# A change to a kernel

A Trainium2 kernel in raw Bass. Each change is traced through the code before it is run; then its result is given, and at the end why.

## The inputs

From the reference program:

~~~python
D_MODEL = 1024
BATCH = 1
SEQ = 256
DEPTH = 1
CHUNK = 64
CONV_DIM = D_MODEL
CONV_WIDTH = 31
GLA_HEADS = 4
GLA_DK = D_MODEL // 2
GLA_DV = D_MODEL
GLA_HK = GLA_DK // GLA_HEADS
GLA_HV = GLA_DV // GLA_HEADS
GATE_RANK = 16
GATE_TAU = 16.0
N_GROUPS = 8
EXPERTS_PER_GROUP = 8
N_EXPERTS = N_GROUPS * EXPERTS_PER_GROUP
TOP_K = 2
D_EXPERT = D_MODEL // 2
MOE_BLOCK = 128
LN_EPS = 1e-5
RMS_EPS = 1e-6
DEEPNORM_ALPHA = (2.0 * DEPTH) ** 0.25
DEEPNORM_BETA = (8.0 * DEPTH) ** -0.25
IN_SPLITS = (CONV_DIM, CONV_DIM, GLA_DK, GLA_DK, GLA_DV, GLA_DV, GATE_RANK, D_MODEL, D_MODEL)
D_IN_PROJ = sum(IN_SPLITS)
N_BRANCH = 4
BRANCH_W = D_MODEL // N_BRANCH
NEG_BIG = -1e30
LOG_FLOOR = 1e-30
HG_HEADS = 4
HG_DK = 128
HG_DV = BRANCH_W // HG_HEADS
POOL_WINDOWS = (2, 4, 8, 16)
POOL_GROUP = BRANCH_W // len(POOL_WINDOWS)
SA_HEADS = 4
SA_DH = BRANCH_W // SA_HEADS
IDX_HEADS = 8
IDX_DH = 64
TOPK_MAX = 256
Q_BLOCK = 128
N_MEM = 256
MEM_HEADS = 4
N_IN = sum(SPLIT_SIZES)
def setup_inputs(seed=0):
    out = dict(first_inputs(seed))
    for name, value in second_inputs(seed + 1).items():
        if name != "x":
            out[name + "_2"] = value
    return out
def setup_inputs(seed=0):
    import zlib
    import numpy as np
    out = dict(_drawn_inputs(seed))
    spreads = {}
    factors = {'b_in': 2.784,
     'conv_b': 3.034,
     'conv_ln_b': 4.501,
     'b_conv_out': 3.788,
     'b_gate_up': 2.757,
     'gla_norm_g': 2.8,
     'b_router_group': 5.668,
     'b_router_expert': 5.751,
     'norm_mem_2': 4.41}
    for name, (base, spread) in spreads.items():
        noise = np.random.default_rng([zlib.crc32(name.encode()), seed]).standard_normal(out[name].shape)
        drawn = base * np.exp(spread * noise) if base else spread * noise
        out[name] = __import__('jax').numpy.asarray(drawn.astype(out[name].dtype))
    for name, factor in factors.items():
        out[name] = (out[name] * factor).astype(out[name].dtype)
    return out
~~~

## The kernel

This version passes the check below. Parts that the changes do not touch are left out, as marked.

~~~python
from contextlib import ExitStack
import numpy as np
import concourse.bass as bass
from concourse import mybir
F32 = mybir.dt.float32
F32R = mybir.dt.float32r
I32 = mybir.dt.int32
ALU = mybir.AluOpType
ACT = mybir.ActivationFunctionType
AX = mybir.AxisListType.X
P = 128
T = 256
TT = T // P
D = 1024
DT = D // P
CHUNK = 64
NC = T // CHUNK
# ... lines 18 to 20 left out
GDK, GDV, RANK = 512, 1024, 16
NG, EPG, NE = 8, 8, 64
DE = 512
ET = DE // P
SLOTS = 32
# ... lines 26 to 28 left out
HH, HDV = 4, 64
# ... lines 30 to 32 left out
FT = FF // P
# ... lines 34 to 40 left out
ALPHA1 = 2.0 ** 0.25
# ... lines 42 to 51 left out
ROW_SIZES = dict(b_k=512, b_v=1024, b_rt=NG + NE)
CONST_SIZES = dict(ident=P, after=P, before=P, ones=P, j1024=P, j256=P, j64=P, chunk_of=2,
# ... lines 54 to 56 left out
def columns(sizes):
    at, out = 0, {}
    for name, n in sizes.items():
        out[name] = (at, n)
        at += n
    return out, at
VEC, NVEC = columns(VEC_SIZES)
ROW, NROW = columns(ROW_SIZES)
STAT, NSTAT = columns(STAT_SIZES)
ROW_SD = dict(ln1=0, ln2=TT, pre=2 * TT, post=3 * TT, ffn=4 * TT, last=5 * TT)
CON, NCON = columns(CONST_SIZES)
# ... lines 68 to 99 left out
class Banks:
    def __init__(self, sem, name):
        self.full = [sem(f"{name}_full{b}") for b in range(8)]
        self.free = [sem(f"{name}_free{b}") for b in range(8)]
        self.uses, self.place, self.turn = [0] * 8, {}, 0
    def take(self, pe, group):
        b = self.turn % 8
        self.turn += 1
        if self.uses[b]:
            pe.wait_ge(self.free[b], self.uses[b])
        self.uses[b] += 1
        self.place[group] = (b, self.uses[b])
        return b
    def wait_full(self, eng, group):
        b, n = self.place[group]
        eng.wait_ge(self.full[b], n)
        return b
# ... lines 117 to 121 left out
class Ring:
    def __init__(self, sem, name, slabs, places):
        self.slabs, self.places, self.last_group = slabs, dict(zip(slabs, places)), {}
        self.landed = {s: sem(f"{name}_landed{s}") for s in sorted(set(places))}
        self.count, self.before, last = {}, {}, {}
        for s, place in zip(slabs, places):
            self.before[s] = last.get(place)
            before = self.count[last[place]] if place in last else 0
            self.count[s] = before + 16 * (2 if s.startswith("br") else 0 if s == "a0" else 1)
            last[place] = s
    def wait_landed(self, pe, slab):
        pe.wait_ge(self.landed[self.slot(slab)], self.count[slab])
        return self.slot(slab)
    def slot(self, slab):
        return self.places[slab]
    def load(self, sp, banks, slab, dst, src):
        self.wait_free(sp, banks, slab)
        sp.dma_start(dst, src).then_inc(self.landed[self.slot(slab)], 16)
    def wait_free(self, sp, banks, slab):
        if self.before[slab]:
            banks.wait_full(sp, self.last_group[self.before[slab]])
class Line:
    def __init__(self, eng):
        self.eng, self.count = eng, {}
    def done(self, ins, sem):
        ins.then_inc(sem, 1)
        self.count[sem.name] = self.count.get(sem.name, 0) + 1
        self.eng.wait_ge(sem, self.count[sem.name])
    def read(self, ins, banks, group):
        ins.then_inc(banks.free_of(group), 1)
# ... lines 152 to 157 left out
IN_SLABS = ["g0", "a1", "g1", "k", "v0", "v1", "q", "r0", "r1", "ga0", "ga1", "gb0", "gb1"]
# ... lines 159 to 164 left out
class Chip:
    def __init__(self, nc, ctx, d):
        self.nc, self.ctx, self.d = nc, ctx, d
        self.names, self.lines = {}, {}
        sb = lambda name, cols, dt=F32: ctx.enter_context(nc.sbuf_tensor(name, [P, cols], dt))
        with nc.sbuf_tensor("shared", [P, SHARED_COLS], F32) as self.shared:
            pass
        self.parts_of = sb("parts", SHARED_COLS, F32R)
        with nc.sbuf_tensor("ring", [P, RING2 * SLOT_COLS], F32) as self.ring:
            pass
        self.ring_parts = [sb(f"ring_parts{i}", SLOT_COLS, F32R) for i in range(RING2)]
        self.arena = sb("arena", 4 * 2048)
        self.con = sb("con", NCON)
        self.vec = sb("vec", NVEC)
        self.wf = sb("wf", DT * RANK)
        self.small = sb("small", GH * NC + GH)
        with nc.sbuf_tensor("rowbuf", [P, DT * T], F32) as self.rowbuf:
            pass
        self.rowbuf_parts = sb("rowbuf_parts", DT * T, F32R)
        self.stats = sb("stats", NSTAT)
        self.rounds_int = sb("rounds_int", 1, I32)
        self.psum = ctx.enter_context(nc.psum_tensor("psum", [P, 8, 512], F32))
        self.banks1 = self.banks2 = Banks(self.sem, "bank")
        self.ring1 = Ring(self.sem, "ring1", SLABS1, [(RING1_FIRST + i) % RING2 for i in range(len(SLABS1))])
        self.ring2 = Ring(self.sem, "ring2", SLABS2, PLACES2)
        self.ring2.before["ff1"] = "gate2_1"
    def sem(self, name):
        if name not in self.names:
            self.names[name] = self.ctx.enter_context(self.nc.semaphore(name))
        return self.names[name]
    def line(self, name, eng):
        return self.lines.setdefault(name, Line(eng))
    def A(self, slot, cols=2048, at=0):
        if slot >= 4:
            a = (slot - 4) * 2048 + at
            return self.shared[:, a:a + cols]
        return self.arena[:, slot * 2048 + at:slot * 2048 + at + cols]
    def parts(self, slot, cols=2048, at=0):
        a = (slot - 4) * 2048 + at
        return self.parts_of[:, a:a + cols]
# ... lines 205 to 209 left out
    def tiles(self, slot, n, w=T, at=0):
        return self.A(slot, n * w, at).rearrange("p (k t) -> p k t", k=n)
# ... lines 212 to 217 left out
    def v(self, name, i=0, n=1):
        a = VEC[name][0] + i
        return self.vec[:, a:a + n]
    def row(self, name, at=0, n=None):
        a, m = ROW[name]
        return self.rowbuf[32:33, a + at:a + at + (m if n is None else n)]
# ... lines 224 to 226 left out
    def gain(self, name):
        place = dict(b_out=(self.arena, 2 * 2048 + D), ln1_g=(self.arena, 3 * 2048), ln1_b=(self.arena, 3 * 2048 + D),
                     ln2_g=(self.rowbuf, 0), ln2_b=(self.rowbuf, D), n_mix_post=(self.arena, 3 * 2048),
                     n_ffn_pre=(self.arena, 3 * 2048 + D), n_ffn_post=(self.rowbuf, 0))
        buf, at = place[name]
        return buf[:, at:at + D]
    def load_gain(self, sp, name):
        sp.dma_start(self.gain(name), self.d["gains"][GAINS.index(name)]).then_inc(self.sem("gains_in"), 16)
    def wait_gain(self, eng, name):
        eng.wait_ge(self.sem("gains_in"), 16 * (GAINS.index(name) + 1))
    def w_gate_up(self):
        return self.rowbuf[0:RANK + 1, 0:GDK]
    def f_low(self, rows=RANK):
# ... lines 240 to 248 left out
    def slab(self, slot, k=DT):
        return self.ring_cols(slot * SLOT_COLS, SLOT_COLS).rearrange("p (k n) -> p k n", k=k)
def pe_group(K, pe, banks, group, weights, acts, out=(slice(0, P), slice(0, T)), bias=None):
# ... lines 252 to 258 left out
    m.then_inc(banks.full[b], 1)
def keep_clocked(K, pe, banks, group, n):
    b = banks.take(pe, group)
    for _ in range(n):
        m = pe.matmul(K.psum[:, b, 0:T], K.c("ident"), K.con[:, CON["after"][0]:CON["after"][0] + T], start=True, stop=True)
    m.then_inc(banks.full[b], 1)
    pe.drain().then_inc(banks.free[b], 1)
def pe_slab_tiles(K, pe, banks, ring, slab, groups, acts, first=0, last=True):
    w = K.slab(ring.wait_landed(pe, slab))
    for m, group in enumerate(groups):
        c = (first + m) * P
        pe_group(K, pe, banks, group, [w[:, k, c:c + P] for k in range(DT)], [acts[:, k, :] for k in range(DT)])
    if last:
        ring.last_group[slab] = groups[-1]
def pe_mean_by_tile(K, pe, banks, group, x, sem):
# ... lines 274 to 277 left out
    m.then_inc(banks.full[b], 1)
def turn_rows(K, pe, banks, name, rows, t):
    for half in range(2):
# ... lines 281 to 284 left out
        m.then_inc(banks.full[b], 1)
# ... lines 286 to 291 left out
def act_affine(K, line, out, x, gain, shift, wanted, sem):
# ... lines 293 to 296 left out
def dve_centre(K, line, banks, group, x, sem):
    b = banks.wait_full(line.eng, group)
    for m in range(DT):
        ins = line.eng.tensor_tensor(x[:, m, :], x[:, m, :], K.psum[:, b, 0:T], ALU.subtract)
        if m < DT - 1:
            line.done(ins, K.sem(sem))
# ... lines 303 to 305 left out
def three_passes(pe, out, w, x, start, stop):
    pe.matmul(out, w[0], x[0], start=start, stop=False)
    pe.matmul(out, w[0], x[1], start=False, stop=False)
    return pe.matmul(out, w[1], x[0], start=False, stop=stop)
# ... lines 310 to 320 left out
class InSplit:
    SLABS = ["g0", "a1", "g1", "k", "v0", "v1", "q", "r0", "r1", "ga0", "ga1"]
    ROWS = ("k", "v0", "v1")
    BUFS = 3
    def __init__(self, K):
        self.K = K
        self.x = [K.parts(s).rearrange("p (k t) -> p k t", k=DT) for s in (11, 15)]
        self.units = 4 * len(self.SLABS)
    def unit(self, slab):
        return 4 * self.SLABS.index(slab)
    def part(self, n, low):
        k = 2 if self.SLABS[n // 4] in self.ROWS else DT
        return self.K.parts(12 + n % self.BUFS, 1024, 1024 * low).rearrange("p (k n) -> p k n", k=k)
    def source(self, eng, n):
        slab, i = self.SLABS[n // 4], n % 4
        w = self.K.slab(self.K.ring1.wait_landed(eng, slab))
        return w[:, 2 * i:2 * i + 2, :] if slab in self.ROWS else w[:, :, i * P:(i + 1) * P]
    def wait_read(self, eng, n):
        slab, i = self.SLABS[n // 4], n % 4
        if slab not in self.ROWS:
            name = slab[:-1] if slab[-1] in "01" else slab
            self.K.banks1.wait_full(eng, f"{name}{i + (4 if slab[-1] == '1' else 0)}")
        elif i == 3:
            self.K.banks1.wait_full(eng, f"{slab}_{TT - 1}")
        else:
            eng.wait_ge(self.K.sem("rows_read"), 3 * self.ROWS.index(slab) + i + 1)
    def high(self, L, n):
        src = self.source(L.eng, n)
        if n >= self.BUFS:
            self.wait_read(L.eng, n - self.BUFS)
        L.done(L.eng.activation(self.part(n, 0), src, ACT.Copy), self.K.sem("in_high"))
    def low(self, L, n):
        src = self.source(L.eng, n)
        L.eng.wait_ge(self.K.sem("in_high"), n + 1)
        L.done(L.eng.tensor_tensor(self.part(n, 1), src, self.part(n, 0).bitcast(F32), ALU.subtract),
# ... lines 356 to 361 stand in the diff
    tiles = lambda name, a, n: [f"{name}{m}" for m in range(a, a + n)]
    q = K.tiles(5, GH)
    k = K.tiles(5, TT, GDK, GH * T)
    v = K.tiles(6, TT, GDV)
    la = K.tiles(10, TT, GDK)
    kdec = K.tiles(10, TT, GDK, TT * GDK)
    state = K.tiles(2, GH, 256, 1024)
    w = K.first_slab(R)
    for m in range(4):
        pe.wait_ge(S(f"first_in{m}"), 16)
        b = B.take(pe, f"a{m}")
        for j in range(DT):
            if m == 0 and j % 4 == 0:
                pe.wait_ge(S(f"x_in{j // 4}"), 16)
            ins = pe.matmul(K.psum[:, b, 0:T], w[:, m, j, :], x[:, j, :], start=(j == 0), stop=(j == DT - 1))
        ins.then_inc(B.full[b], 1)
    R.last_group["a0"] = "a3"
    split = InSplit(K)
    def slab_tiles(slab, name, a, some=range(4)):
        for m in some:
# ... lines 382 to 384 left out
            for j in range(DT):
                ins = three_passes(pe, K.psum[:, b, 0:T], [split.part(n, i)[:, j, :] for i in range(2)],
                                   [p[:, j, :] for p in split.x], j == 0, j == DT - 1)
            ins.then_inc(B.full[b], 1)
    pe.wait_ge(S("x_low"), DT)
    for slab, name, a in (("g0", "g", 0), ("a1", "a", 4), ("g1", "g", 4)):
# ... lines 391 to 395 left out
    def rows(slab, name, bias):
# ... lines 397 to 400 left out
        for i in range(4):
# ... lines 402 to 404 left out
            for t in range(TT):
                for j in range(2):
                    xt = [p[:, 2 * i + j, t * P:(t + 1) * P] for p in split.x]
                    ins = three_passes(pe, K.psum[:, banks[t], :], xt, [p[:, j, :] for p in w], False, i == 3 and j == 1)
                if i == 3:
                    ins.then_inc(B.full[banks[t]], 1)
            if i < 3:
                ins.then_inc(S("rows_read"), 1)
    row = K.row
# ... lines 414 to 428 left out
    m.then_inc(B.full[b], 1)
    slab_tiles("q", "q", 0)
    pe.wait_ge(S("keys_decayed"), 1)
    for c in range(NC):
        t, r = c // 2, slice(CHUNK * (c % 2), CHUNK * (c % 2) + CHUNK)
        for pair in range(2):
# ... lines 435 to 438 left out
            m.then_inc(B.full[b], 1)
# ... lines 440 to 450 left out
        m.then_inc(B.full[b], 1)
# ... lines 452 to 455 left out
    for t in range(TT):
        for h in range(GH):
            c = t * GH + h
            for i in range(2):
                m = pe.matmul(K.psum[:, b, c:c + 1], sq[:, 2 * h + i, t * P:(t + 1) * P], K.c("j256")[:, 0:1],
                              start=(i == 0), stop=(i == 1))
    m.then_inc(B.full[b], 1)
    slab_tiles("ga0", "ga", 0, range(2, 4))
    pe.wait_ge(S("o_rstd"), 1)
    for pair in range(2):
        b = B.take(pe, f"o_rstd{pair}")
        for h in (2 * pair, 2 * pair + 1):
            for t in range(TT):
                c = 256 * (h % 2) + t * P
                m = pe.matmul(K.psum[:, b, c:c + P], K.stat("o_rstd", t * GH + h).to_broadcast([P, P]), K.c("ident"),
# ... lines 471 to 478 stand in the diff
    y = K.tiles(7, DT)
    pe_slab_tiles(K, pe, B, R, "go0", tiles("go", 0, 4), y)
    pe.wait_ge(S("gla_conv"), GLA_CONV["conv_sum"])
    conv, squares = K.tiles(3, DT), K.tiles(1, DT)
    pe_group(K, pe, B, "conv_mean", [K.c("j1024")] * DT, [conv[:, j, :] for j in range(DT)])
    pe_slab_tiles(K, pe, B, R, "go1", tiles("go", 4, 2), y, last=False)
    pe.wait_ge(S("conv_squares"), 1)
    pe_group(K, pe, B, "conv_var", [K.c("j1024")] * DT, [squares[:, j, :] for j in range(DT)])
    pe_slab_tiles(K, pe, B, R, "go1", tiles("go", 6, 2), y, first=2)
    pe.wait_ge(S("mem_squares"), 1)
# ... lines 489 to 514 stand in the diff
        if t:
            keep_clocked(K, pe, B, "clocked0", 5)
        pe.wait_ge(S("x1"), t + 1)
        turn_rows(K, pe, B, "turn_x", K.tiles(1, TT, D), t)
        b = B.take(pe, f"logits{t}")
        o = K.psum[:, b, 0:NG + NE]
        for k in range(DT):
            if k % 4 == 0:
                B.wait_read(pe, f"turn_x{t}_{k // 4}")
            pe.matmul(o, V.x[:, k, t * P:(t + 1) * P], V.w_router[:, k, :], start=(k == 0), stop=False)
        pe.matmul(o, K.con[32:33, CON["ones"][0]:CON["ones"][0] + P], K.row("b_rt"), start=False, stop=True)\
          .then_inc(B.full[b], 1)
def block1_act(K, act):
    B, S, L = K.banks1, K.sem, K.line("act", act)
    ps = K.psum
    sg = K.tiles(4, DT)
    def evac(group, out, func, bias=0.0, scale=1.0, rows=slice(0, P), cols=slice(0, T)):
        b = B.wait_full(act, group)
        L.read(act.activation(out, ps[rows, b, cols], func, bias=bias, scale=scale), B, group)
    split, x = InSplit(K), K.tiles(0, DT)
    for m in range(DT):
        if m % 4 == 0:
            act.wait_ge(S(f"x_in{m // 4}"), 16)
        L.done(act.activation(split.x[0][:, m, :], x[:, m, :], ACT.Copy), S("x_high"))
# ... lines 539 to 547 left out
        L.done(act.activation(flat, flat, ACT.Exp, scale=-1.0), S("soft_steps"))
        L.done(act.activation(flat, flat, ACT.Ln, bias=1.0), S("soft"))
    def outputs(slab, i):
        if slab in ("g0", "g1"):
# ... lines 552 to 555 left out
        elif slab == "k":
            if i == 0:
                act.wait_ge(S("ones_row"), 1)
                evac("f", K.f_low(), ACT.Identity, bias=K.vec[0:RANK, VEC["b_f"][0]:VEC["b_f"][0] + 1],
                     rows=slice(0, RANK))
# ... lines 561 to 567 left out
        elif slab in ("v0", "v1"):
# ... lines 569 to 574 left out
        elif slab in ("r0", "r1"):
            m = i + 4 * int(slab[1])
            evac(f"r{m}", K.tiles(7, DT)[:, m, :], ACT.Silu, bias=K.v("b_r", m))
        elif slab in ("ga0", "ga1"):
# ... lines 579 to 585 left out
    for n in range(split.units + split.BUFS):
        if n < split.units:
            split.high(L, n)
        done = n - split.BUFS
        if done < 0:
            continue
        slab, i = InSplit.SLABS[done // 4], done % 4
# ... lines 593 to 595 left out
        elif slab in ("r0", "r1") and i % 2:
            c = 2 * int(slab[1]) + i // 2
            evac(f"o{c}", o[:, :, c * CHUNK:(c + 1) * CHUNK], ACT.Copy, cols=slice(0, 512))
            if c == NC - 1:
                L.done(act.activation(K.A(10), K.A(4), ACT.Square), S("o_squares"))
        elif slab == "ga0" and i == 1:
            b = B.wait_full(act, "o_ms")
            L.read(act.activation(K.stat("o_rstd", 0, TT * GH), ps[:, b, 0:TT * GH], ACT.Sqrt, bias=K.c("rms_eps")),
# ... lines 604 to 609 stand in the diff
    act.wait_ge(S("gla_conv"), GLA_CONV["conv_centred"])
    L.done(act.activation(K.A(1), K.A(3), ACT.Square), S("conv_squares"))
    act_std(K, L, B, "conv_var", K.rstd(0), "ln_eps")
    act.preload_act_table(ACT.Silu)
    act.wait_ge(S("conv_normed"), 1)
# ... lines 615 to 621 stand in the diff
        L.done(act.activation(K.stat("sd", t), K.stat("mean_var", 2 * t + 1), ACT.Sqrt, bias=K.c("ln_eps")), S("row_sd"))
        for half in range(2 - t):
            g = f"turn_x{t}_{half}"
            B.wait_full(act, g)
            L.read(act.activation(x1[:, 4 * half:4 * half + 4, t * P:(t + 1) * P], turned(K, B, "turn_x", t, half),
                                  ACT.Copy), B, g)
        b = B.wait_full(act, f"logits{t}")
        L.read(act.activation(router_views(K).logits[:, t, :], ps[:, b, 0:NG + NE], ACT.Copy), B, f"logits{t}")
    act.preload_act_table(ACT.Exp)
def block1_dve(K, dve):
    B, S, L = K.banks1, K.sem, K.line("dve", dve)
    ps = K.psum
# ... lines 634 to 638 left out
    for m in range(DT):
        dve.wait_ge(S("x_high"), m + 1)
        L.done(dve.tensor_tensor(split.x[1][:, m, :], x[:, m, :], split.x[0][:, m, :].bitcast(F32), ALU.subtract),
               S("x_low"))
    conv = K.tiles(3, DT)
    cw = K.v("conv_w", 0, DT * CW).rearrange("p (k w) -> p k w", k=DT)
    taps, tap, after, turn = S("taps"), [0] * DT, [0] * DT, [0]
    def some_taps(tiles, n):
        for _ in range(n):
# ... lines 648 to 652 left out
            if w == 0:
                ins = dve.tensor_scalar(conv[:, m, :], u[:, m, 0:T], cw[:, m, 0:1], K.v("conv_b", m), ALU.mult, ALU.add)
            else:
                dve.wait_ge(taps, after[m])
                ins = dve.scalar_tensor_tensor(conv[:, m, :], u[:, m, w:w + T], cw[:, m, w:w + 1], conv[:, m, :],
                                               ALU.mult, ALU.add)
            ins.then_inc(taps, 1)
# ... lines 660 to 678 left out
    def next_state(c):
        if c == 0:
            B.wait_read(dve, "chunk_sum")
        for h in range(GH):
# ... lines 683 to 685 left out
            if c == 0:
                ins = dve.tensor_copy(state[:, h, :], kv)
            else:
                B.wait_full(dve, f"o{c - 1}")
                ins = dve.scalar_tensor_tensor(state[:, h, :], state[:, h, :], dec[:, h, c:c + 1], kv,
# ... lines 691 to 711 left out
        done = n - split.BUFS
# ... lines 713 to 741 left out
    ga, gb = K.tiles(8, DT), K.tiles(9, DT)
# ... lines 743 to 746 left out
    def gate_conv(m):
        b = B.wait_full(dve, f"co{m}")
        B.wait_read(dve, f"ga{m}")
        L.read(dve.scalar_tensor_tensor(ga[:, m, :], ps[:, b, 0:T], K.v("b_co", m), ga[:, m, :], ALU.add, ALU.mult),
               B, f"co{m}")
        L.done(dve.tensor_tensor(ga[:, m, :], ga[:, m, :], gb[:, m, :], ALU.add), S("merged1"))
    for m in range(4):
        gate_gla(m)
    b = B.wait_full(dve, "conv_mean")
    L.read(dve.tensor_tensor(conv, conv, wide(ps[:, b, 0:T], DT), ALU.subtract), B, "conv_mean")
# ... lines 757 to 784 stand in the diff
        b = B.wait_full(dve, g)
        L.read(dve.tensor_tensor(x1[:, t, cols], ps[:, b, :], x1[:, t, cols], ALU.add), B, g)
        L.done(dve.bn_stats(K.stat("bn", 12 * t + 6 * s, 6), x1[:, t, cols]), S("dve_steps"))
    for t in range(TT):
        for s in range(2):
            add_out(t, s)
        L.done(dve.bn_aggr(K.stat("mean_var", 2 * t, 2), K.stat("bn", 12 * t, 12)), S("ln1_stats"))
        L.done(dve.scalar_tensor_tensor(x1[:, t, :], x1[:, t, :], K.stat("mean_var", 2 * t), K.gain("ln1_g"),
                                        ALU.subtract, ALU.mult), S("dve_steps"))
        dve.wait_ge(S("row_sd"), ROW_SD["ln1"] + t + 1)
        L.done(dve.reciprocal(K.stat("rstd", t), K.stat("sd", t)), S("dve_steps"))
        L.done(dve.scalar_tensor_tensor(x1[:, t, :], x1[:, t, :], K.stat("rstd", t), K.gain("ln1_b"),
                                        ALU.mult, ALU.add), S("x1"))
    g = f"turn_x{TT - 1}_1"
    B.wait_full(dve, g)
    L.read(dve.tensor_copy(K.tiles(0, DT)[:, 4:8, (TT - 1) * P:], turned(K, B, "turn_x", TT - 1, 1)), B, g)
def block1_sp(K, sp):
    S, R, d = K.sem, K.ring1, K.d
# ... lines 803 to 815 left out
    def load(slab):
        if slab in IN_SLABS:
            src = d["w_in"][IN_SLABS.index(slab)]
        else:
            w = dict(co="w_conv_out", go="w_gla_out", wo="w_out")[slab[:2]]
            src = d[w][int(slab[2])]
        before = R.before[slab]
        if before in InSplit.SLABS:
            split.wait_low(sp, split.unit(before) + 3)
        elif before:
            R.wait_free(sp, K.banks1, slab)
        sp.dma_start(K.ring_cols(R.slot(slab) * SLOT_COLS, SLOT_COLS), src).then_inc(R.landed[R.slot(slab)], 16)
    load("g0")
    load_params(K, sp)
    sp.dma_start(K.wf[:, :], d["w_in_f"]).then_inc(S("params_in"), 16)
    for slab in SLABS1[2:-4]:
        load(slab)
    sp.wait_ge(S("o_squares"), 1)
    sp.dma_start(moe_views(K).w_router, d["w_router"].rearrange("(k p) n -> p k n", p=P)).then_inc(S("router_in"), 16)
    sp.wait_ge(S("gla_conv"), GLA_CONV["gla_in"])
    K.banks1.wait_full(sp, "ga7")
    sp.dma_start(K.A(11, NCON2), d["consts2"]).then_inc(S("second_in"), 16)
    sp.dma_start(K.tiles(10, DT), d["mem"].rearrange("(k p) t -> p k t", p=P)).then_inc(S("second_in"), 16)
    K.load_gain(sp, "b_out")
    for slab in SLABS1[-4:]:
        load(slab)
# ... lines 842 to 847 stand in the diff
    S, d = K.sem, K.d
    eng.dma_start(K.vec[:, :], d["vecs"]).then_inc(S("params_in"), 16)
    eng.dma_start(K.con[:, :], d["consts"]).then_inc(S("params_in"), 16)
    eng.dma_start(K.rowbuf[32:33, 0:NROW], d["rows"]).then_inc(S("params_in"), 16)
    eng.dma_start(K.w_gate_up(), d["w_gate_up"]).then_inc(S("params_in"), 16)
CUTS = 4
SLABS3 = [(name, cut) for name in ("w1", "w3", "w2") for cut in range(CUTS)]
RSLABS = 8
# ... lines 856 to 862 stand in the diff
        x = K.tiles(0, DT)
        x_rows = K.tiles(1, TT, D)
        total = K.tiles(2, TT, D)
        picked = K.tiles(3, DT, P)
        sel = K.tiles(3, TT, P, 1024)
        wsel = K.tiles(3, TT, P, 1280)
# ... lines 869 to 872 left out
        w_router = K.tiles(5, DT, NG + NE)
        place = K.tiles(5, TT, NE, 576)
        weight = K.tiles(5, TT, NE, 704)
        chosen = K.tiles(5, TT, NE, 832)
    return V
class MoeRing:
    def __init__(self, K):
        self.K = K
    def slab(self, i, k):
        place = PLACES[i % RSLABS]
        if place >= RING:
            cols = self.K.A(6 + 2 * (place - RING), SLOT_COLS)
        else:
            cols = self.K.ring_cols(place * SLOT_COLS, SLOT_COLS)
        return cols.rearrange("p (e k n) -> p e k n", e=QUAD, k=k)
    def landed(self, i):
        return self.K.sem(f"moe_landed{i % RSLABS}")
    def passed(self, i):
        return self.K.sem(f"moe_read{i % RSLABS}")
    def index(self, half, name, cut):
        return half * len(SLABS3) + SLABS3.index((name, cut))
    def wait_landed(self, eng, n, i):
        eng.wait_ge(self.landed(i), n * (16 * USES) + 16 * (i // RSLABS + 1))
    def wait_passed(self, eng, n, i):
        eng.wait_ge(self.passed(i), n * USES + i // RSLABS + FREED + 1)
def moe_pe(K, pe):
    S, ps, B = K.sem, K.psum, K.banks1
# ... lines 900 to 914 left out
        for part in range(2):
# ... lines 916 to 975 left out
    pe.drain().then_inc(S("moe_over"), 1)
def moe_act(K, act):
    S, ps, B, L = K.sem, K.psum, K.banks1, K.line("act", act)
    V = moe_views(K)
    W = router_views(K)
# ... lines 981 to 987 left out
    L.done(act.activation(K.A(2), K.A(1), ACT.Copy, scale=ALPHA1), S("total_added"))
    act.wait_ge(S("over"), 1)
    L.done(act.activation(W.over, W.over, ACT.Copy, accum_out=W.count), S("rounds_counted"))
    ring, bound = MoeRing(K), act.alloc_register("act_rounds")
    last_of = lambda half, name: ring.index(half, name, CUTS - 1)
    def quad(pair, half):
        n = pair * PAIR + half
        act.wait_ge(S("picked"), n * 2 + 2)
        act.activation(K.A(3, 512, 512), ps[:, MOE_BANK["pick"][1], :], ACT.Copy).then_inc(S("picked_act"), 1)
# ... lines 997 to 1002 left out
        act.activation(V.wsel_t, ps[:, MOE_BANK["turn_sel"], 0:T], ACT.Copy).then_inc(S("sel_saved"), 1)
        act.wait_ge(S("h_turned"), n + 1)
        act.activation(K.A(4, DE, DE), ps[:, MOE_BANK["turn_h"], :], ACT.Copy).then_inc(S("h_saved"), 1)
        ring.wait_passed(act, pair, last_of(half, "w2"))
        act.activation(K.A(4, 512, 1536), ps[:, MOE_BANK["down"][1], :], ACT.Copy).then_inc(S("y_act"), 1)
# ... lines 1008 to 1023 left out
NO_VALUE = 3e38
def router_views(K):
    class W:
        logits = K.tiles(5, TT, NG + NE, 960)
        group8 = K.tiles(5, TT, 8, 1104)
# ... lines 1029 to 1035 left out
        expert8 = K.tiles(5, TT, 8, 1316)
# ... lines 1037 to 1047 left out
def moe_dve(K, dve):
    S, ps, B, L = K.sem, K.psum, K.banks1, K.line("dve", dve)
    V, W = moe_views(K), router_views(K)
# ... lines 1051 to 1091 left out
    def quad(pair, q, half):
# ... lines 1093 to 1111 left out
        for j, bank in enumerate(MOE_BANK["put"]):
            dve.wait_ge(S("put"), n * 4 + j + 1)
            part = K.A(2, 512, 512 * j)
            dve.tensor_tensor(part, part, ps[:, bank, :], ALU.add).then_inc(S("total_added"), 1)
        dve.wait_ge(S("total_added"), n * 4 + 5)
    with dve.Fori(0, bound) as r:
# ... lines 1118 to 1120 left out
        ins = dve.tensor_scalar(K.A(5, TT * NE, 576), K.A(5, TT * NE, 576), -float(SLOTS), None, ALU.add)
        ins.then_inc(S("round_moved"), 1)
# ... lines 1123 to 1137 left out
def moe_pool(K, pool):
    S, B, W, L = K.sem, K.banks1, router_views(K), K.line("pool", pool)
# ... lines 1140 to 1145 left out
def moe_sp(K, sp):
    S, d = K.sem, K.d
# ... lines 1148 to 1159 left out
    for t in range(TT):
        K.banks1.wait_full(sp, f"logits{t}")
# ... lines 1162 to 1166 left out
    whole = PAIR * len(SLABS3)
# ... lines 1168 to 1174 left out
    sp.wait_ge(ring.passed(3), rounds * pairs * USES + FREED)
# ... lines 1176 to 1178 left out
class Views2:
    def __init__(self, K):
        half = lambda s, h: K.tiles(s, HH, T, 1024 * h)
        pair = lambda s, q: K.tiles(s, 2, T, 512 * q)
        self.h, self.u = K.tiles(0, TT, D), K.tiles(1, DT)
        self.qf, self.key = half(2, 0), half(2, 1)
        self.b, self.logf = half(3, 0), half(3, 1)
        self.decay, self.qd = half(4, 0), half(4, 1)
        self.kd, self.att = half(5, 0), half(5, 1)
        self.prob = [pair(12, i) for i in range(4)]
        self.prob_t = self.prob
        self.hi, self.hg, self.pz, self.sq = (pair(6, i) for i in range(4))
        self.sk = K.A(7, T)
        self.sv = K.tiles(7, TT, ADH, 256)
        self.iq = K.tiles(7, 4, T, 384)
        self.ik = K.A(7, T, 1408)
        self.iw = K.tiles(7, TT, IH, 1664)
        self.rstd = K.A(7, T, 1680)
        self.stat = lambda a, n: K.A(7, n, 1936 + a)
        self.least, self.sums = self.stat(8, 2 * AH), self.stat(24, 2 * AH)
        self.mq, self.mk, self.mv, self.ya = (pair(8, i) for i in range(4))
        self.gate = [K.A(14 + i // DT, T, T * (i % DT)) for i in range(GATES)]
        self.yb, self.yc, self.ym, self.relu1 = (pair(9, i) for i in range(4))
        self.mem = K.tiles(10, DT)
        self.score, self.work, self.not_kept, self.relu2 = (pair(1, i) for i in range(4))
        self.kdec = K.A(10, 1024).rearrange("p (t h k) -> p t h k", t=TT, h=HH)
        self.state = K.A(5, 3 * HH * HDV).rearrange("p (c h v) -> p c h v", c=3, h=HH)
        self.merged = K.tiles(2, DT)
        self.w_rows = K.tiles(10, DT, ADH + IH, 1024)
        self.pool_w = K.wf[:, :].rearrange("p (g d) -> p g d", g=2)
class MidSplit:
    UNITS = ([("z1", i, f"hf{i}") for i in range(4)] + [("z2", 2 + i, f"hg{i}") for i in range(2)]
# ... lines 1211 to 1214 left out
    def __init__(self, K):
        self.K = K
        whole = lambda a: a.rearrange("p (k t) -> p k t", k=DT)
        self.u = whole(K.parts(13)), whole(K.rowbuf_parts[:, :])
        self.highs = K.ring_parts[HIGHS][:, :].rearrange("p (k n) -> p k n", k=DT)
    def of(self, slab):
        return [n for n, u in enumerate(self.UNITS) if u[0] == slab]
    def part(self, n, low):
        slab, i, _ = self.UNITS[n]
        if not low:
            return self.highs[:, :, n % self.DEPTH * P:(n % self.DEPTH + 1) * P]
        return self.K.ring_parts[self.K.ring2.slot(slab)][:, :].rearrange("p (k n) -> p k n", k=DT)[:, :, i * P:(i + 1) * P]
    def high(self, L, n):
        slab, i, _ = self.UNITS[n]
        src = self.K.slab(self.K.ring2.wait_landed(L.eng, slab))[:, :, i * P:(i + 1) * P]
        if n >= self.DEPTH:
            self.K.banks2.wait_full(L.eng, self.UNITS[n - self.DEPTH][2])
        L.done(L.eng.activation(self.part(n, 0), src, ACT.Copy), self.K.sem("mid_high"))
    def low(self, L, n):
        slab, i, _ = self.UNITS[n]
        src = self.K.slab(self.K.ring2.slot(slab))[:, :, i * P:(i + 1) * P]
        L.eng.wait_ge(self.K.sem("mid_high"), n + 1)
        L.done(L.eng.tensor_tensor(self.part(n, 1), src, self.part(n, 0).bitcast(F32), ALU.subtract),
               self.K.sem("mid_low"))
UNITS_UP, UNITS = 2 * FT, 3 * FT
PART_BUFS = 4
class Split:
    def __init__(self, K):
        self.K = K
        whole = lambda s, n, at=0: K.parts(s, n * T, at).rearrange("p (k t) -> p k t", k=n)
        self.u = whole(4, DT), whole(5, DT)
        hid = K.parts(6, 2 * FT * T).rearrange("p (q f t) -> p q f t", q=2, f=FT)
        self.hidden = hid[:, 0], hid[:, 1]
        self.gated = K.arena[:, 2048:2048 + FT * T].rearrange("p (f t) -> p f t", f=FT)
    def part(self, n, low):
        return self.K.parts(12 + n % PART_BUFS, 1024, 1024 * low)
    def source(self, eng, n):
        K, R = self.K, self.K.ring2
# ... lines 1253 to 1259 left out
    def high(self, L, n):
        K, B, before = self.K, self.K.banks2, n - PART_BUFS
        src = self.source(L.eng, n)
        if before >= UNITS_UP:
            L.eng.wait_ge(K.sem("down_read"), before - UNITS_UP + 1)
        elif before >= 0:
            B.wait_full(L.eng, f"ff{before}")
        L.done(L.eng.activation(self.shaped(n, 0), src, ACT.Copy), K.sem("unit_high"))
    def low(self, L, n):
        K = self.K
        src = self.source(L.eng, n)
        L.eng.wait_ge(K.sem("unit_high"), n + 1)
        L.done(L.eng.tensor_tensor(self.shaped(n, 1), src, self.shaped(n, 0).bitcast(F32), ALU.subtract),
               K.sem("unit_low"))
def second_pe(K, pe):
    B, R, S, ps = K.banks2, K.ring2, K.sem, K.psum
# ... lines 1276 to 1278 left out
    pe.wait_ge(S("mem_normed"), DT)
    pe.wait_ge(S("puts_read"), 1)
    w = K.slab(R.wait_landed(pe, "mem"))
# ... lines 1282 to 1293 left out
    for m in range(4):
        b = B.take(pe, f"hq{m}")
        for k in range(DT):
            if m == 0 and k % 4 == 0:
                pe.wait_ge(S("u"), 3 + k // 4)
            ins = pe.matmul(ps[:, b, 0:T], w[:, k, m * P:(m + 1) * P], x[:, k, :], start=(k == 0), stop=(k == DT - 1))
        ins.then_inc(B.full[b], 1)
# ... lines 1301 to 1303 left out
    def split_tiles(slab, some=range(4)):
        for n in mid.of(slab):
# ... lines 1306 to 1313 left out
            m.then_inc(B.full[b], 1)
        R.last_group[slab] = group
    split_tiles("z1")
    def rows(w, name, c, n):
# ... lines 1318 to 1320 left out
    def level(i):
# ... lines 1322 to 1324 left out
        for t in range(TT):
# ... lines 1326 to 1329 left out
            m.then_inc(B.full[b], 1)
    def scores(name, h, q, keys):
# ... lines 1332 to 1335 left out
        m.then_inc(B.full[b], 1)
    def turn_probs(name, h, parts):
        pe.wait_ge(S(f"{name}_done"), parts * (h + 1))
# ... lines 1339 to 1343 left out
        m.then_inc(B.full[b], 1)
# ... lines 1345 to 1356 left out
        R.last_group[slab] = f"br{i}_{DT - 1}"
# ... lines 1358 to 1484 left out
    sp = Split(K)
# ... lines 1486 to 1495 left out
    def down_tile(f, t):
        n = UNITS_UP + f
        for half in range(2):
            cols = slice(512 * half, 512 * half + 512)
            ins = three_passes(pe, ps[:, down[t, half], :], [p[:, f, t * P:(t + 1) * P] for p in sp.hidden],
# ... lines 1501 to 1504 left out
    for f in range(FT):
        pe.wait_ge(S("unit_low"), UNITS_UP + f + 1)
        pe.wait_ge(S("hidden_low"), f + 1)
        ins = down_tile(f, 0)
# ... lines 1509 to 1512 left out
def second_act(K, act):
    B, S, ps, L = K.banks2, K.sem, K.psum, K.line("act", act)
# ... lines 1515 to 1517 left out
        L.read(act.activation(out, ps[rows, b, cols], func, bias=bias, scale=scale), B, group)
# ... lines 1519 to 1542 left out
        L.done(act.activation(K.A(4, 1024), K.A(4, 1024), ACT.Exp, scale=-1.0), S("level_exp"))
    def exps(name, masked):
        for h in range(AH):
            act.wait_ge(S(f"{name}_least"), h + 1)
            b = B.place[f"{name}{h}"][0]
            for t in range(TT):
                i = TT * h + t
                src = V.prob[h][:, t, :] if masked else ps[:, b, t * T:(t + 1) * T]
                ins = act.activation(V.prob[h][:, t, :], src, ACT.Exp, bias=V.least[:, i:i + 1],
# ... lines 1552 to 1618 left out
    for g in range(4):
        r = slice(64 * (g % 2), 64 * (g % 2) + 64)
        evac(f"pool{g}", V.yb[r, g // 2, :], scale=K.vec[r, VEC["pool_s"][0] + g // 2:VEC["pool_s"][0] + g // 2 + 1],
             rows=r)
# ... lines 1623 to 1666 left out
    sp = Split(K)
# ... lines 1668 to 1710 left out
    B, S, ps, L = K.banks2, K.sem, K.psum, K.line("dve", dve)
# ... lines 1712 to 1792 left out
            dve.sem_inc(S("merged"), 1)
# ... lines 1794 to 1798 left out
        src = z
# ... lines 1800 to 1894 left out
    whole = b_all.rearrange("p (h c s) -> p h c s", h=HH, c=NC)
# ... lines 1896 to 1935 left out
    sp = Split(K)
# ... lines 1937 to 1997 left out
    S, R, B, d = K.sem, K.ring2, K.banks2, K.d
    by_tile = lambda w: w.rearrange("(k p) n -> p k n", p=P)
    def load(slab, src, k=DT):
        view = K.slab(R.slot(slab), k)
        R.load(sp, B, slab, view[:, 0:src.shape[1], 0:src.shape[2]], src)
    load("mem", by_tile(d["w_mem_kv_2"]))
# ... lines 2004 to 2017 left out
        src = d["w_branch_2"].rearrange("(a b) (k p) n -> b p a k n", b=2, p=P)[first]
        slab = f"br{first}{first + 2}"
# ... lines 2020 to 2036 left out
        slot = R.slot(slab)
# ... lines 2038 to 2068 left out
    con, con2 = constants()
# ... lines 2070 to 2105 left out
        K = Chip(nc, ctx, d)
# ... lines 2107 to 2147 left out
~~~

## The check

Each version is built for the chip and then run in the instruction-level simulator with its race detector on. The run must end, and the outputs must be finite and agree with the reference within bounds. A version can fail by a data race, a semaphore race, a deadlock, NaN or inf, wrong values, a read of memory that it has not written, or a refusal by the build. The simulator fills memory that was never written with NaN and refuses most reads of bytes that still belong to an earlier tile.

## Change 1, to the kernel above

~~~diff
--- before.py
+++ after.py
@@ -356,6 +356,37 @@
                self.K.sem("in_low"))
     def wait_low(self, eng, n):
         eng.wait_ge(self.K.sem("in_low"), n + 1)
+class OutSplit:
+    UNITS = [(slab, i) for slab in ("co1", "wo0") for i in range(4)]
+    BUFS = 4
+    FIRST = 4 * len(InSplit.SLABS)
+    def __init__(self, K):
+        self.K = K
+        whole = lambda s: K.parts(s).rearrange("p (k t) -> p k t", k=DT)
+        self.conv, self.merged = (whole(7), whole(6)), (whole(9), whole(8))
+    def columns(self, slab, i):
+        return (slice(0, DT), slice(i * P, i * P + P)) if slab == "co1" else (slice(2 * i, 2 * i + 2), slice(0, 512))
+    def part(self, n, low):
+        slab, i = self.UNITS[n]
+        k, c = self.columns(slab, i)
+        if low:
+            return self.K.ring_parts[self.K.ring1.slot(slab)][:, :].rearrange("p (k n) -> p k n", k=DT)[:, k, c]
+        return self.K.parts(14 + n % self.BUFS // 2, 1024, 1024 * (n % 2)).rearrange("p (k n) -> p k n", n=c.stop - c.start)
+    def high(self, L, n):
+        slab, i = self.UNITS[n]
+        k, c = self.columns(slab, i)
+        src = self.K.slab(self.K.ring1.wait_landed(L.eng, slab))[:, k, c]
+        if n >= self.BUFS:
+            self.K.banks1.wait_full(L.eng, f"co{4 + n - self.BUFS}")
+        L.done(L.eng.activation(self.part(n, 0), src, ACT.Copy), self.K.sem("in_high"))
+    def low(self, L, n):
+        slab, i = self.UNITS[n]
+        k, c = self.columns(slab, i)
+        L.eng.wait_ge(self.K.sem("in_high"), self.FIRST + n + 1)
+        L.done(L.eng.tensor_tensor(self.part(n, 1), self.K.slab(self.K.ring1.slot(slab))[:, k, c],
+                                   self.part(n, 0).bitcast(F32), ALU.subtract), self.K.sem("in_low"))
+    def wait_low(self, eng, n):
+        eng.wait_ge(self.K.sem("in_low"), self.FIRST + n + 1)
 def block1_pe(K, pe):
     B, R, S = K.banks1, K.ring1, K.sem
     x = K.tiles(0, DT)
@@ -471,8 +502,7 @@
                               start=True, stop=True)
         m.then_inc(B.full[b], 1)
     slab_tiles("ga1", "ga", 4)
-    for i in (0, 1):
-        pe.drain().then_inc(S(f"moe_read{i}"), FREED)
+    pe.drain().then_inc(S("moe_read0"), FREED)
     for s in range(2):
         pe_slab_tiles(K, pe, B, R, f"gb{s}", tiles("gb", 4 * s, 4), x)
     pe.wait_ge(S("gla_conv"), GLA_CONV["gla_in"])
@@ -489,26 +519,40 @@
     pe_group(K, pe, B, "mem_ms", [K.c("j1024")] * DT, [K.tiles(6, DT)[:, j, :] for j in range(DT)])
     pe.wait_ge(S("conv_act"), DT)
     cu = K.tiles(4, DT)
+    pe_slab_tiles(K, pe, B, R, "co0", tiles("co", 0, 4), cu)
+    pe.drain().then_inc(S("moe_read1"), FREED)
+    out = OutSplit(K)
+    pe.wait_ge(S("x_low"), DT + 1)
+    for n in range(4):
+        b = B.take(pe, f"co{4 + n}")
+        out.wait_low(pe, n)
+        for j in range(DT):
+            ins = three_passes(pe, K.psum[:, b, 0:T], [out.part(n, i)[:, j, :] for i in range(2)],
+                               [p[:, j, :] for p in out.conv], j == 0, j == DT - 1)
+        ins.then_inc(B.full[b], 1)
+    R.last_group["co1"] = "co7"
+    for i in (2, 3):
+        pe.drain().then_inc(S(f"moe_read{i}"), FREED)
+    m8 = K.tiles(8, DT)
+    for t in range(TT):
+        tokens = slice(t * P, (t + 1) * P)
+        b = B.take(pe, f"wo{t}_0")
+        for j in range(DT):
+            if t == 0:
+                out.wait_low(pe, 4 + j // 2)
+                pe.wait_ge(S("merged_low"), j + 1)
+            ins = three_passes(pe, K.psum[:, b, :], [p[:, j, tokens] for p in out.merged],
+                               [out.part(4 + j // 2, i)[:, j % 2, :] for i in range(2)], j == 0, j == DT - 1)
+        ins.then_inc(B.full[b], 1)
+        w = K.slab(R.wait_landed(pe, "wo1"))
+        b = B.take(pe, f"wo{t}_1")
+        for j in range(DT):
+            ins = pe.matmul(K.psum[:, b, :], m8[:, j, tokens], w[:, j, :], start=(j == 0), stop=(j == DT - 1))
+        ins.then_inc(B.full[b], 1)
     for s in range(2):
-        pe_slab_tiles(K, pe, B, R, f"co{s}", tiles("co", 4 * s, 4), cu)
-        pe.drain().then_inc(S(f"moe_read{2 + s}"), FREED)
-        if s == 0:
-            pe.drain().then_inc(S("moe_read4"), FREED)
-    m8 = K.tiles(8, DT)
-    for t in range(TT):
-        for s in range(2):
-            w = K.slab(R.wait_landed(pe, f"wo{s}"))
-            b = B.take(pe, f"wo{t}_{s}")
-            for j in range(DT):
-                if s == t == 0:
-                    pe.wait_ge(S("merged1"), j + 1)
-                ins = pe.matmul(K.psum[:, b, :], m8[:, j, t * P:(t + 1) * P], w[:, j, :], start=(j == 0),
-                                stop=(j == DT - 1))
-            ins.then_inc(B.full[b], 1)
-            if t == TT - 1:
-                R.last_group[f"wo{s}"] = f"wo1_{s}"
-                pe.drain().then_inc(S(f"moe_read{5 + s}"), FREED)
-    pe.drain().then_inc(S("moe_read7"), FREED)
+        R.last_group[f"wo{s}"] = f"wo1_{s}"
+    for i in range(4, RSLABS):
+        pe.drain().then_inc(S(f"moe_read{i}"), FREED)
     V = moe_views(K)
     pe.wait_ge(S("router_in"), 16)
     for t in range(TT):
@@ -604,6 +648,9 @@
                    B, "o_ms")
     for m in range(DT):
         evac(f"gb{m}", K.tiles(9, DT)[:, m, :], ACT.Sigmoid, bias=K.v("b_gb", m))
+    out = OutSplit(K)
+    for n in range(4):
+        out.high(L, n)
     act.wait_ge(S("second_in"), 32)
     L.done(act.activation(K.A(6), K.A(10), ACT.Square), S("mem_squares"))
     act.preload_act_table(ACT.Sqrt)
@@ -615,7 +662,15 @@
     for m in range(DT):
         L.done(act.activation(K.tiles(4, DT)[:, m, :], K.tiles(3, DT)[:, m, :], ACT.Silu,
                               bias=K.v("cln_b", m), scale=K.v("cln_g", m)), S("conv_act"))
+    B.wait_full(act, "go7")
+    L.done(act.activation(out.conv[0], K.tiles(4, DT), ACT.Copy), S("x_high"))
     act_std(K, L, B, "mem_ms", K.A(5, T, 1756), "rms_eps")
+    for m in range(DT):
+        if m >= 4:
+            out.high(L, m)
+        act.wait_ge(S("merged1"), m + 1)
+        L.done(act.activation(out.merged[0][:, m, :], K.tiles(8, DT)[:, m, :], ACT.Copy), S("merged_high"))
+    act.preload_act_table(ACT.Sqrt)
     x1 = K.tiles(0, DT)
     for t in range(TT):
         act.wait_ge(S("ln1_stats"), t + 1)
@@ -757,28 +812,44 @@
     dve.sem_inc(S("gla_conv"), 1)
     for m in (4, 5):
         gate_gla(m)
+    out = OutSplit(K)
+    for n in range(2):
+        out.low(L, n)
     dve_rstd(K, L, B, "conv_var", K.rstd(0))
     L.done(dve.tensor_tensor(conv, conv, wide(K.rstd(0), DT), ALU.mult), S("conv_normed"))
     for m in (6, 7):
         gate_gla(m)
+    for n in range(2, 4):
+        out.low(L, n)
     x1, W = K.tiles(1, TT, D), router_views(K)
     mem, mem_rstd = K.tiles(10, DT), K.A(5, T, 1756)
+    dve.wait_ge(S("x_rows_in"), 16)
+    K.wait_gain(dve, "b_out")
+    for t in range(TT):
+        L.done(dve.scalar_tensor_tensor(x1[:, t, :], x1[:, t, :], ALPHA1, K.gain("b_out"), ALU.mult, ALU.add),
+               S("dve_steps"))
+    for a in (W.group8, W.expert8):
+        L.done(dve.memset(a, NO_VALUE), S("dve_steps"))
+    B.wait_full(dve, "mem_ms")
+    dve.wait_ge(S("x_high"), DT + 1)
+    L.done(dve.tensor_tensor(out.conv[1], K.tiles(4, DT), out.conv[0].bitcast(F32), ALU.subtract), S("x_low"))
+    def merged_low(m):
+        dve.wait_ge(S("merged_high"), m + 1)
+        L.done(dve.tensor_tensor(out.merged[1][:, m, :], ga[:, m, :], out.merged[0][:, m, :].bitcast(F32), ALU.subtract),
+               S("merged_low"))
     for m in range(DT):
         gate_conv(m)
         if m == 0:
             dve_rstd(K, L, B, "mem_ms", mem_rstd)
         else:
-            for j in (m - 1,) if m < DT - 1 else (m - 1, m):
-                L.done(dve.scalar_tensor_tensor(mem[:, j, :], mem[:, j, :], K.v("n_mem", j), mem_rstd, ALU.mult,
-                                                ALU.mult), S("mem_normed"))
-        if m == 3:
-            dve.wait_ge(S("x_rows_in"), 16)
-            K.wait_gain(dve, "ln1_b")
-            for t in range(TT):
-                L.done(dve.scalar_tensor_tensor(x1[:, t, :], x1[:, t, :], ALPHA1, K.gain("b_out"), ALU.mult, ALU.add),
-                       S("dve_steps"))
-            for a in (W.group8, W.expert8):
-                L.done(dve.memset(a, NO_VALUE), S("dve_steps"))
+            merged_low(m - 1)
+        for j in {1: (0, 1), 2: (2, 3, 4), 3: (5, 6, 7)}.get(m, ()):
+            L.done(dve.scalar_tensor_tensor(mem[:, j, :], mem[:, j, :], K.v("n_mem", j), mem_rstd, ALU.mult, ALU.mult),
+                   S("mem_normed"))
+        if m >= 4:
+            out.low(L, m)
+    merged_low(DT - 1)
+    K.wait_gain(dve, "ln1_b")
     def add_out(t, s):
         cols = slice(512 * s, 512 * s + 512)
         g = f"wo{t}_{s}"
@@ -842,6 +913,7 @@
     K.banks1.wait_full(sp, "conv_var")
     sp.dma_start(K.tiles(1, TT, D), d["x_rows"].rearrange("(t p) n -> p t n", p=P)).then_inc(S("x_rows_in"), 16)
     sp.wait_ge(S("conv_act"), DT)
+    K.wait_gain(sp, "b_out")
     for name in ("ln1_g", "ln1_b"):
         K.load_gain(sp, name)
 def load_params(K, eng):
@@ -856,7 +928,7 @@
 PAIR = 2
 USES = PAIR * len(SLABS3) // RSLABS
 FREED = 2
-PLACES = (4, 5, 2, 3, 6, 0, 1, 7)
+PLACES = (4, 2, 3, 6, 5, 0, 1, 7)
 MOE_BANK = dict(pick=(0, 1), turn_sel=2, up=(3, 4), turn_h=5, down=(6, 7), put=(0, 1, 3, 4))
 def moe_views(K):
     class V:
~~~

### Trace

1. The hunks in order.
- New class `OutSplit`: split buffers in slots 14 and 15 for highs, lows written over the ring slab; `conv` in slots 7 and 6, `merged` in slots 9 and 8; counts on `in_high` and `in_low` offset by 44.
- `block1_pe`, first part: `moe_read1` no longer released after `ga1`.
- `block1_pe`, second part: `co0` stays plain, `co1` becomes three passes, `wo0` becomes three passes on `out.merged`, `wo1` stays a plain matmul on `m8`; the `moe_read` releases move.
- `block1_act`: four `high` calls after the `gb` evacuations; then a copy of slot 4 to slot 7; then `high` 4 to 7 and `merged_high`.
- `block1_dve`: `low` calls, the `x1` prelude moved earlier, `out.conv[1]`, `merged_low`, `mem` normalisation regrouped.
- `block1_sp`: a wait on `b_out`'s gain before the ln1 gains.
- `PLACES` is permuted.

2. Do the offset counts fit? `InSplit` has 11 slabs of 4 units, so 44 increments of `in_high` and of `in_low`. `FIRST = 4 * len(InSplit.SLABS)` is 44; unit 0 waits for 45 and unit 7 for 52. Act issues 0 to 3 and then 4 to 7, and DVE the same. The counts agree.

3. High buffers: `14 + n % self.BUFS // 2` parses as `(n % 4) // 2`, giving 14, 14, 15, 15 at offsets 0 and 1024. Are these still held by `InSplit`? Its parts are slots 12 to 14 and its low x is slot 15, both last read by PE in `slab_tiles("ga1", ...)`. Act reaches `out.high` after evacuating `gb7`, whose increment is on a later matmul, and the Trainium skill's TensorE page states that MATMULs complete in program order. Closed. Reuse at n=4 to 7 waits for `co4` to `co7`, the groups that read units 0 to 3.

4. Low parts go over the slab itself. For `co1` unit 0, `low` reads columns 0:128 of all 8 k and writes the same bytes after `in_high` reached 45, so the high copy has already been taken. For `wo0` unit 4+i the region is k 2i:2i+2, 512 columns. The regions are disjoint between units, and PE waits on `in_low`. Closed.

5. `out.conv[0]` is slot 7, where `y` lay; act waits for `go7`, the last group reading it. `out.conv[1]` is slot 6, which held the memory squares; DVE waits `mem_ms` full. PE waits `x_low` at DT + 1 = 9, DVE's ninth increment. `conv[1]` is the copy source minus slot 7, and slot 4 itself is left whole for `co0`. Closed.

6. Could the engines block each other? At m=4 act runs `out.high(4)` (needs `wo0` landed and `co4` full), then needs `merged1` 5. DVE at m=4 runs `gate_conv(4)` first, giving `merged1` 5, then `merged_low(3)` which needs `merged_high` 4, already produced by act's trip m=3, then `out.low(4)` needing `in_high` 49, produced by act before its wait on `merged1` 5. At m=7 the last `merged_low(7)` needs `merged_high` 8, which follows `merged1` 8. PE's `co4` needs `in_low` 45, which DVE issued before `gate_gla(6)`. No cycle appears in these lines.

7. MoE places. The code of `ring_cols` and the value of `RING` are left out. The old releases pair index 2 with place 2 after `co0`, 3 with 3 after `co1`, 5 and 6 with 0 and 1 after the `wo` slabs. The new pairing is index 1 to place 2 after `co0`, 2 to 3 and 3 to 6 after `co1`, and 4 to 7 to places 5, 0, 1, 7 after `wo`. Place 4 alone is released after `ga1`. Place 5 is now held longer, consistent with slots 14 and 15 being reused. Nothing printed contradicts this.

8. The `x1` prelude: DVE waits `x_rows_in` 16 and `b_out`'s gain; SP issues both before it needs `conv_act`. The later `K.wait_gain(dve, "ln1_b")` still stands before `add_out`. Closed.

9. Now `merged`. The constructor says `self.merged = ..., (whole(9), whole(8))`, so high is slot 9 and low is slot 8. `ga, gb = K.tiles(8, DT), K.tiles(9, DT)`, and `gate_conv` leaves the sum in `ga`, slot 8. Does writing slot 9 lose `gb`? Tile m of `gb` is consumed by `gate_conv(m)` before `merged1` reaches m+1, which act awaits. Closed for slot 9.

10. Slot 8: for m=0, act copies `K.tiles(8, DT)[:, 0, :]` rounded into slot 9. Then DVE's `merged_low(0)` computes `ga[:, 0, :]` minus slot 9 and writes `out.merged[1][:, 0, :]`. Is that another buffer than `ga`? `parts(8)` takes columns from (8 - 4) * 2048 = 8192 of `parts_of`, and `A(8)` takes columns from 8192 of `shared`. `shared` is opened and closed just before `parts` is allocated, the aliasing the passing code relies on (`InSplit` writes parts in 12 to 14, `OutSplit` treats tiles(8) likewise). So the write replaces the sum by its rounding remainder, in place. The same holds for m=3 and for m=7 via `merged_low(DT - 1)`.

11. Who reads slot 8 afterwards? In PE, `wo{t}_0` uses `out.merged` in three passes and is right: high and low together make the sum. For the other half, `m8 = K.tiles(8, DT)` and `pe.matmul(K.psum[:, b, :], m8[:, j, tokens], w[:, j, :], ...)`. By t=0 PE has waited `merged_low` up to 8 in the `wo0_0` loop, so all eight tiles of slot 8 are already remainders when `wo0_1` runs. At t=1 the same. High, in slot 9, takes no part in `wo{t}_1`.

12. Consequence: `wo0_1` and `wo1_1` hold only the rounding remainder times `wo1`, a tiny fraction of the true product. `add_out(t, 1)` adds that to `x1` columns 512 to 1023, so the branch output is effectively absent from half the model width. LayerNorm then takes its statistics over these rows, and router logits, expert choice and the second block follow from them. Everything stays finite.

13. Weighing: every schedule meets this, because the waits force the overwrite before the read; the accesses are ordered, so the race detector has nothing there. No earlier build refusal, race or deadlock was found in the printed lines. Forecast: the run ends with finite but wrong outputs, from `m8` being read after `merged_low` replaced it.

Verdict before the run: it gives wrong values (chance of passing: 4 in 100).

### Result

The version read memory that it had not written, or went out of bounds.

~~~text
RuntimeError: Attempt to read data for sbuf tensor shared (id: 6) accessed memory that's potentially conflicting with
  - parts (line 169, 
~~~

## Trying a fix

Steps 10 and 11 found it: `m8` reads slot 8 through `shared` after `merged_low` wrote it through `parts`, the pair that the cut message names. The simulator refuses that read before step 12's wrong values can form. The repair must give `wo1` the full sum.

~~~diff
--- before.py
+++ after.py
@@ -534,5 +534,4 @@
     for i in (2, 3):
         pe.drain().then_inc(S(f"moe_read{i}"), FREED)
-    m8 = K.tiles(8, DT)
     for t in range(TT):
         tokens = slice(t * P, (t + 1) * P)
@@ -548,5 +547,7 @@
         b = B.take(pe, f"wo{t}_1")
         for j in range(DT):
-            ins = pe.matmul(K.psum[:, b, :], m8[:, j, tokens], w[:, j, :], start=(j == 0), stop=(j == DT - 1))
+            for i in range(2):
+                ins = pe.matmul(K.psum[:, b, :], out.merged[i][:, j, tokens].bitcast(F32), w[:, j, :],
+                                start=(j == 0 and i == 0), stop=(j == DT - 1 and i == 1))
         ins.then_inc(B.full[b], 1)
     for s in range(2):
~~~

Both halves are now read through `parts`, and their sum times `wo1` restores the product in plain F32. The `wo0_0` loop already waits for all eight `merged_low` tiles, so no wait, slot or semaphore count changes. Each group has 16 matmuls with one start and one stop. The left-out users of `shared` may hide a second conflict, and the moved releases could still race, but the printed order supports a pass. Chance of passing: 85 in 100.

The patched version passed the check.

The run confirms that reading both halves through `parts` ends the refusal and gives outputs within bounds; the patched version was not run on a chip. It cures the fault: `wo1` again multiplies the merged sum. The change's splits stay, but each `wo{t}_1` group takes 16 matmuls instead of 8. Another place to mend is the constructor's `whole(8)`: a low half kept elsewhere would leave `m8` whole.

## Why change 1 failed

The rule that decides is the check's own: most reads of bytes that still belong to another tile are refused, this matmul's read of `m8` among them, however well semaphores order them. Before the change, `gate_conv` wrote slot 8 and PE read it under the same name, `K.tiles(8, DT)`, and no printed line of block 1 wrote there through `parts`.

A chip would be harmed by the code's own arithmetic: `wo0_1` and `wo1_1` would multiply only the remainder (not run).

The trace in hindsight. Steps 10 and 11 reached the right lines, and step 10 even set `parts_of` and `shared` at the same column 8192. Step 13 went wrong in its forecast: "the race detector has nothing there" is true, but the step took ordered accesses to mean that the simulator would refuse no read, and passed straight to finite wrong values. The check's refusal of a read of another tile's bytes was not applied, although `sb("parts", SHARED_COLS, F32R)` showed a second named tensor over the range of `shared`.

Step 7 also left out an old release that the change moves: `moe_read4`, index 4 and place 6, came after `co0`; the new code frees place 6 after `co1`. That is later, so it did not cause this result. The effect described in step 12 stands as what the values would be, not run.

To carry over. When a change writes a split half through one tensor name over another's bytes, list every later read under the old name that no new write under that name precedes. Here such a read is refused before wrong values can show, even when semaphores order it.
